# A change to a kernel

A Trainium2 kernel in Tile for eight cores. Each change is traced through the code before it is run; then its result is given, and at the end why.

## The inputs

From the reference program:

~~~python
D_MODEL = 1024
BATCH = 1
SEQ = 512
DEPTH = 2
CHUNK = 64
N_META = 16
META_PAD = CHUNK - N_META
N_A_LAYERS = DEPTH // 2
N_B_LAYERS = DEPTH - N_A_LAYERS
ROPE_THETA = 10000.0
NORM_EPS = 1e-6
NEG_INF = -1e30
RET_HEADS = 4
RET_QK_DIM = D_MODEL // RET_HEADS
RET_V_DIM = 2 * RET_QK_DIM
RET_QK_WIDTH = RET_HEADS * RET_QK_DIM
RET_VAL_WIDTH = RET_HEADS * RET_V_DIM
RET_IN_WIDTH = 2 * RET_QK_WIDTH + 2 * RET_VAL_WIDTH
SWA_HEAD_DIM = 64
SWA_Q_HEADS = D_MODEL // SWA_HEAD_DIM
SWA_KV_HEADS = 4
SWA_GROUP = SWA_Q_HEADS // SWA_KV_HEADS
SWA_WINDOW = 128
WINDOW_CHUNKS = SWA_WINDOW // CHUNK
KV_WIDTH = SWA_KV_HEADS * SWA_HEAD_DIM
N_GROUPS = 4
EXPERTS_PER_GROUP = 4
N_EXPERTS = N_GROUPS * EXPERTS_PER_GROUP
EXPERT_FF = 256
TOP_K_INNER = 2
kernel_name = "yoco_retention_swa_sink_hier_moe"
_drawn_inputs = setup_float32
def setup_float32(seed: int = 0) -> dict:
    key = jax.random.key(0)
    ks = jax.random.split(key, 24)
    f32 = jnp.float32
    def nrm(k, shape, fan_in):
        return jax.random.normal(k, shape, f32) * (fan_in ** -0.5)
    def gain(k, shape):
        return 1.0 + 0.02 * jax.random.normal(k, shape, f32)
    return {
        "x": jax.random.normal(ks[0], (BATCH, SEQ, D_MODEL), f32),
        "meta_tokens": jax.random.normal(ks[1], (N_META, D_MODEL), f32),
        "ret_norm": gain(ks[2], (N_A_LAYERS, D_MODEL)),
        "ret_w_in": nrm(ks[3], (N_A_LAYERS, D_MODEL, RET_IN_WIDTH), D_MODEL),
        "ret_w_out": nrm(ks[4], (N_A_LAYERS, RET_VAL_WIDTH, D_MODEL), RET_VAL_WIDTH),
        "kv_norm": gain(ks[5], (D_MODEL,)),
        "kv_w": nrm(ks[6], (D_MODEL, 2 * KV_WIDTH), D_MODEL),
        "kv_b": 0.02 * jax.random.normal(ks[7], (2 * KV_WIDTH,), f32),
        "swa_norm": gain(ks[8], (N_B_LAYERS, D_MODEL)),
        "swa_w_q": nrm(ks[9], (N_B_LAYERS, D_MODEL, SWA_Q_HEADS * SWA_HEAD_DIM), D_MODEL),
        "swa_b_q": 0.02 * jax.random.normal(ks[10], (N_B_LAYERS, SWA_Q_HEADS * SWA_HEAD_DIM), f32),
        "swa_sinks": 0.5 * jax.random.normal(ks[11], (N_B_LAYERS, SWA_Q_HEADS), f32),
        "swa_w_o": nrm(ks[12], (N_B_LAYERS, SWA_Q_HEADS * SWA_HEAD_DIM, D_MODEL), SWA_Q_HEADS * SWA_HEAD_DIM),
        "swa_b_o": 0.02 * jax.random.normal(ks[13], (N_B_LAYERS, D_MODEL), f32),
        "moe_norm": gain(ks[14], (DEPTH, D_MODEL)),
        "moe_w_group": nrm(ks[15], (DEPTH, D_MODEL, N_GROUPS), D_MODEL),
        "moe_w_router": nrm(ks[16], (DEPTH, D_MODEL, N_EXPERTS), D_MODEL),
        "moe_w_gate": nrm(ks[17], (DEPTH, N_EXPERTS, D_MODEL, EXPERT_FF), D_MODEL),
        "moe_w_up": nrm(ks[18], (DEPTH, N_EXPERTS, D_MODEL, EXPERT_FF), D_MODEL),
        "moe_w_down": nrm(ks[19], (DEPTH, N_EXPERTS, EXPERT_FF, D_MODEL), EXPERT_FF),
        "final_norm": gain(ks[20], (D_MODEL,)),
    }
def setup_float32(seed=0):
    import zlib
    import numpy as np
    out = dict(_drawn_inputs(seed))
    spreads = {}
    factors = {'kv_norm': 6.954,
     'swa_norm': 7.414,
     'swa_b_q': 5.684,
     'swa_sinks': 8.0,
     'final_norm': 8.7,
     'kv_b': 3.83,
     'swa_b_o': 8.0}
    for name, (base, spread) in spreads.items():
        noise = np.random.default_rng([zlib.crc32(name.encode()), seed]).standard_normal(out[name].shape)
        drawn = base * np.exp(spread * noise) if base else spread * noise
        out[name] = __import__('jax').numpy.asarray(drawn.astype(out[name].dtype))
    for name, factor in factors.items():
        out[name] = (out[name] * factor).astype(out[name].dtype)
    return out
def setup_inputs():
    return {k: jnp.asarray(v).astype(jnp.bfloat16) for k, v in setup_float32(0).items()}
~~~

## The kernel

This version passes the check below. Parts that the changes do not touch are left out, as marked.

~~~python
import contextlib
import numpy as np
import ml_dtypes
import concourse.bass as bass
from concourse import mybir
from concourse.kernels.custom_comms.operand import DstId, remote_transfer
from concourse.libnrt import (
    TRN2_NUM_CORES_PER_NODE,
    PhysicalAddress,
    get_dma_mask_from_physical,
    logical_to_physical_core_id,
)
DBG = {}
BF = mybir.dt.bfloat16
F16 = mybir.dt.float16
F32 = mybir.dt.float32
F32R = mybir.dt.float32r
AO = mybir.AluOpType
AF = mybir.ActivationFunctionType
AX = mybir.AxisListType
ALL = ("core_a", "core_b", "hbm")
GROUPS = [list(range(8))]
EPS = 1e-6
PAIR_ENGINES = 16
XO = (0, 128, 272, 400, 256)
def input_shard_spec():
    return {
        "moe_w_gate": (None, ALL, None, None),
        "moe_w_up": (None, ALL, None, None),
        "moe_w_down": (None, ALL, None, None),
    }
def _tables():
# ... lines 33 to 46 left out
    inv1 = np.tile(inv1, 4)
# ... lines 48 to 56 left out
def kernel(tc, ins, outs):
    nc = tc.nc
    out = outs[0]
    V, A, G, PE, SP = nc.vector, nc.scalar, nc.gpsimd, nc.tensor, nc.sync
# ... lines 61 to 70 left out
    hd = pid // 2
    hf = pid % 2
    def mm(o, l, r, st, sp, skip=False):
        PE.matmul(o, l, r, start=st, stop=sp, skip_group_check=skip)
    def coll(o, i, **kw):
        with tc.collective(replica_groups=GROUPS, shared_outs=[o], sems=1) as cc:
            (r,) = cc.sems
            inc = cc.remote_dma_broadcast_einops(o, i, remote_sem=r, **kw)
            cc.wait_inc(r, inc, acquire=[o])
    def coll2(outs_, ins_, **kw):
        with tc.collective(replica_groups=GROUPS, shared_outs=outs_, sems=len(outs_)) as cc:
            incs = [cc.remote_dma_broadcast_einops(o, i, remote_sem=r, **kw) for o, i, r in zip(outs_, ins_, cc.sems)]
            for o, r, inc in zip(outs_, cc.sems, incs):
                cc.wait_inc(r, inc, acquire=[o])
    def pair_exchange(T):
        with tc.collective(replica_groups=GROUPS, shared_outs=[T], sems=2) as cc:
# ... lines 87 to 106 left out
            cc.wait_inc(passed, ready.remote_sem_inc(), acquire=[T])
    def dbg(name, ap):
        if name in DBG:
            SP.dma_start(out=DBG[name][:], in_=ap)
    with (
        tc.sbuf_pool(name="cst", bufs=1) as cp,
        tc.sbuf_pool(name="wts", bufs=1) as wp,
        contextlib.ExitStack() as big,
    ):
        cur = []
        def bank(name, shape, dt=F32):
            return cur[-1].tile(shape, dt, name=name, tag="bank")
        nwarm = [0]
        def warm(n):
            nwarm[0] += 1
            ps = bank(f"warm{nwarm[0]}", [128, 512])
            for _ in range(n):
                tc.keep_in_program_order(PE.matmul(ps[:], wsrc[:, 0:128], wsrc[:], start=True, stop=True))
        def pin(ins):
            tc.keep_in_program_order(ins)
        def preload(func):
            tc.keep_in_program_order(nc.scalar.preload_act_table(func))
        wsrc = cp.tile([128, 512], BF, name="wsrc")
        V.memset(wsrc[:], 0.0)
        idb = cp.tile([128, 128], BF, name="idb")
        A.dma_start(out=idb[:], in_=t_idb[:, :])
        gr0 = cp.tile([8, 128], BF, name="gr0")
        A.dma_start(out=gr0[:], in_=ins["ret_norm"][0].rearrange("(k p) -> k p", p=128))
        idh = cp.tile([128, 128], F16, name="idh")
        graw = cp.tile([48, 128], BF, name="graw")
        gains = cp.tile([128, 7, 8], F32, name="gains")
        def gain(i, n, k0=0, k1=8):
            return gains[:, i, k0:k1].unsqueeze(2).to_broadcast([128, k1 - k0, n])
        ones_r = cp.tile([128, 128], F32R, name="ones_r")
        ones_f = cp.tile([128, 128], F32, name="ones_f")
        G.memset(ones_f[:], 1.0)
        G.tensor_copy(ones_r[:], ones_f[:])
        epsc = cp.tile([128, 1], F32, name="epsc")
        G.memset(epsc[:], EPS)
        ones_b = cp.tile([128, 128], BF, name="ones_b")
        G.memset(ones_b[:], 1.0)
        xo = cp.tile([66, 1024], BF, name="xo")
        h0T = cp.tile([128, 8, 66], F32, name="h0T", tag="hA")
        def moe_weights(i, after=None):
            wgs, wus, wds = [], [], []
            for e in range(2):
                wg = wp.tile([128, 8, 256], BF, name=f"wg{i}{e}", tag=f"wg{e}")
                wu = wp.tile([128, 8, 256], BF, name=f"wu{i}{e}", tag=f"wu{e}")
                wd = wp.tile([128, 2, 1024], BF, name=f"wd{i}{e}", tag=f"wd{e}")
# ... lines 156 to 163 left out
        def rms_rep(pool, hT, n, name):
            sq = pool.tile([128, 8, n], F32R, name=name + "_sq")
            A.activation(out=sq[:], in_=hT, func=AF.Square)
            ps = bank(name + "_ps", [128, n])
            for k in range(8):
                mm(ps[:], ones_r[:], sq[:, k, :], k == 0, k == 7)
            rm = pool.tile([128, n], F32, name=name + "_m")
            r = pool.tile([128, n], F32, name=name + "_r")
            A.activation(out=rm[:], in_=ps[:], func=AF.Sqrt, scale=1.0 / 1024, bias=epsc[:, 0:1])
            V.reciprocal(out=r[:], in_=rm[:])
            return sq, rm, r
        wrs = [cp.tile([128, 8, 20], BF, name=f"wr{i}") for i in range(2)]
        wrgs = [cp.tile([128, 8, 20], F32, name=f"wrg{i}") for i in range(2)]
        wkvv = wp.tile([128, 8, 256], BF, name="wkvv")
        w1 = wp.tile([128, 8, 1024], BF, name="w1")
        wk = wp.tile([128, 8, 256], BF, name="wk")
        wq = wp.tile([128, 8, 1024], BF, name="wq")
        def attention_operands(pool):
            kvb = cp.tile([1, 512], BF, name="kvb")
            SP.dma_start(out=kvb[:], in_=ins["kv_b"][:].unsqueeze(0))
            bq0 = pool.tile([1, 1024], BF, name="bq0")
            SP.dma_start(out=bq0[:], in_=ins["swa_b_q"][:, :])
            bk = cp.tile([1, 256], BF, name="bk")
            bq = cp.tile([1, 1024], BF, name="bq")
# ... lines 188 to 191 left out
            cs1 = cp.tile([128, 2, 66], F32, name="cs1")
            SP.dma_start(out=cs1[:], in_=t_cs1[bass.ds(pid, 1)].rearrange("a p c f -> (a p) c f"))
            mrow = cp.tile([128, 144], BF, name="mrow")
            SP.dma_start(out=mrow[:], in_=t_msk[bass.ds(pid, 1)].rearrange("a p f -> (a p) f"))
            sinkb = cp.tile([128, 8], BF, name="sinkb")
            sv = ins["swa_sinks"][0].rearrange("(g w) -> w g", w=2)
            for w in range(2):
                SP.dma_start(out=sinkb[64 * w : 64 * w + 64, :], in_=sv[w].unsqueeze(0).to_broadcast([64, 8]))
            return kvb, bk, bq, cs1, mrow, sinkb
        with tc.sbuf_pool(name="ret", bufs=1) as rp:
            QX = rp.tile([128, 2, 4, 2, 256], F16, name="QX")
            QM = rp.tile([128, 4, 2, 16], F16, name="QM")
            VS = rp.tile([128, 2, 8], F32, name="VS")
            G.memset(VS[:], 0.0)
            vh = [rp.tile([128, 256], F16, name=f"vh{b}") for b in range(5)]
            vl = [rp.tile([128, 256], F16, name=f"vl{b}") for b in range(5)]
            sg = rp.tile([128, 2, 528], F32, name="sg")
            sdh = [rp.tile([128, 512 - 128 * b if b < 4 else 528], F16, name=f"sdh{b}") for b in range(5)]
            sdl = [rp.tile([128, 512 - 128 * b if b < 4 else 528], F16, name=f"sdl{b}") for b in range(5)]
            wo = rp.tile([128, 16, 1024], BF, name="wo")
# ... lines 212 to 219 left out
            ):
                cur.append(pj)
                win = ins["ret_w_in"][0]
                def wcols(off, k0=0, k1=8):
                    return win[128 * k0 : 128 * k1, bass.ds(off, 256)].rearrange("(k p) f -> p k f", p=128)
                xs = jp.tile([128, 4, 1024], BF, name="xs")
                xm = jp.tile([16, 1024], BF, name="xm")
                xv = ins["x"][0].rearrange("(b p) d -> p b d", p=128)
                wq_ = jp.tile([128, 8, 256], BF, name="wq_", tag="wr0")
                wk_ = jp.tile([128, 8, 256], BF, name="wk_", tag="wr1")
                preload(AF.Sqrt)
                SP.dma_start(out=xs[:, :, 0:256], in_=xv[:, :, 0:256])
                A.dma_start(out=xm[:], in_=ins["meta_tokens"][:, :])
                SP.dma_start(out=wq_[:, 0:4, :], in_=wcols(hd * 256, 0, 4))
                A.dma_start(out=wk_[:, 0:4, :], in_=wcols(hd * 256 + 1024, 0, 4))
                SP.dma_start(out=xs[:, :, 256:512], in_=xv[:, :, 256:512])
                SP.dma_start(out=xs[:, :, 512:1024], in_=xv[:, :, 512:1024])
                SP.dma_start(out=wq_[:, 4:8, :], in_=wcols(hd * 256, 4, 8))
                A.dma_start(out=wk_[:, 4:8, :], in_=wcols(hd * 256 + 1024, 4, 8))
                idf = jp.tile([128, 128], F32, name="idf")
                SP.dma_start(out=idf[:], in_=t_idf[:, :])
                csw = jp.tile([128, 2, 272], F32, name="csw")
                SP.dma_start(out=csw[:], in_=t_cs0[:, :, bass.ds(hf * 256, 272)])
                wv_ = wp.tile([128, 8, 256], BF, name="wv_", tag="raw0")
                SP.dma_start(out=wv_[:], in_=wcols(hd * 512 + hf * 256 + 2048))
                wg_ = wp.tile([128, 8, 256], BF, name="wg_", tag="raw1")
                SP.dma_start(out=wg_[:], in_=wcols(hd * 512 + hf * 256 + 4096))
                dec = jp.tile([128, 512], F32, name="dec")
                SP.dma_start(out=dec[:], in_=t_dec[bass.ds(hd, 1)].rearrange("a p f -> (a p) f"))
                decm = jp.tile([16, 528], F32, name="decm")
                SP.dma_start(out=decm[:], in_=t_decm[bass.ds(hd, 1)].rearrange("a p f -> (a p) f"))
                for q in range(4):
                    SP.dma_start(out=wo[:, 4 * q : 4 * q + 4, :], in_=ins["ret_w_out"][0, 512 * q : 512 * q + 512, :].rearrange("(t p) d -> p t d", p=128))
                for i, src in enumerate((ins["moe_norm"][0], ins["moe_norm"][1], ins["kv_norm"], ins["swa_norm"][0], ins["final_norm"], ins["swa_b_o"][0])):
                    SP.dma_start(out=graw[8 * i : 8 * i + 8, :], in_=src[:].rearrange("(k p) -> k p", p=128))
                SP.dma_start(out=idh[:], in_=t_idh[:, :])
                for i in range(2):
                    SP.dma_start(out=wrs[i][:, :, 0:4], in_=ins["moe_w_group"][i].rearrange("(k p) e -> p k e", p=128))
                    SP.dma_start(out=wrs[i][:, :, 4:20], in_=ins["moe_w_router"][i].rearrange("(k p) e -> p k e", p=128))
                SP.dma_start(out=xo[0:64, :], in_=ins["x"][0, bass.ds(pid * 64, 64), :])
                SP.dma_start(out=xo[64:66, :], in_=ins["meta_tokens"][bass.ds(pid * 2, 2), :])
                XH = jp.tile([128, 8, 528], F16, name="XH")
                XL = jp.tile([128, 8, 528], F16, name="XL")
# ... lines 263 to 267 left out
                ss = jp.tile([128, 5], F32, name="ss")
                G.memset(ss[:], 1.0)
                pqk = [bank(f"pqk{j}", [128, 272]) for j in range(4)]
                for k in range(8):
                    sl = slice(128 * k, 128 * k + 128)
                    xt = xtp.tile([128, 528], BF, name=f"xt{k}", tag="xt")
# ... lines 274 to 288 left out
                rtk = jp.tile([128, 5], F32, name="rtk")
                A.activation(out=rtk[:], in_=ss[:], func=AF.Sqrt, scale=1.0 / 1024, bias=epsc[:, 0:1])
                V.reciprocal(out=rtk[:], in_=rtk[:])
                rrep = jp.tile([128, 528], F32, name="rrep")
                prr = xtp.tile([128, 512], F32, name="prr", tag="xt")
                prm = xtp.tile([128, 16], F32, name="prm", tag="xt")
                for b in range(5):
                    n = 128 if b < 4 else 16
                    dg = jp.tile([128, 128], F32, name=f"dg{b}", tag=f"dg{b}")
# ... lines 298 to 300 left out
                    else:
                        mm(prm[:], ones_f[0:16, :], dg[0:16, 0:16], True, True)
                A.copy(rrep[:, 0:256], prr[:, 0:256])
                A.copy(rrep[:, 256:272], prm[:])
                A.copy(rrep[:, 272:528], prr[:, 256:512])
                preload(AF.Silu)
                V.tensor_mul(csw[:], csw[:], rrep[:, win_].unsqueeze(1).to_broadcast([128, 2, 272]))
                x_, m_ = bass.ds(hf * 16, 256), bass.ds((1 - hf) * 256, 16)
                hx = bass.ds(hf, 1)
                for q in range(2):
                    f = jp.tile([128, 2, 272], F32, name=f"f{q}")
                    t = [jp.tile([128, 272], F32, name=f"t{q}{z}", tag=f"rt{z}") for z in range(2)]
                    p0, p1 = pqk[2 * q], pqk[2 * q + 1]
                    V.tensor_mul(f[:, 0, :], p0[:], csw[:, 0, :])
                    V.tensor_mul(t[0][:], p1[:], csw[:, 1, :])
# ... lines 316 to 318 left out
                    G.tensor_add(f[:, 1, :], f[:, 1, :], t[1][:])
                    for dst, src in ((lambda z: QX[:, hx, z, :, :].rearrange("p a m t -> p (a m) t"), f[:, :, x_]), (lambda z: QM[:, z, :, :], f[:, :, m_])):
                        A.copy(dst(2 * q), src)
                        V.tensor_sub(dst(2 * q + 1), src, dst(2 * q))
                pair_exchange(QX[:])
                vf = [jp.tile([128, 256], F32, name=f"vf{b}") for b in range(5)]
# ... lines 325 to 332 left out
                def after(x, *tiles):
                    for w in tiles:
                        G.tensor_copy(w[0:1, 0, 0:1], x)
                mw0 = moe_weights(0, VS[0:1, 0, 0:1])
                pg = [[bank(f"pg{m}{c}", [128, 272]) for c in range(2)] for m in range(2)]
                def gproj(m):
                    for i, X in enumerate((XH, XL)):
                        for k in range(8):
                            for c in range(2):
                                mm(pg[m][c][:, 0 : 272 - 16 * c], wg_[:, k, m * 128 : m * 128 + 128], X[:, k, 272 * c : 272 + 256 * c], i == 0 and k == 0, i == 1 and k == 7)
                    for c in range(2):
                        w = 272 - 16 * c
                        gx = jp.tile([128, 272], F32, name=f"gx{m}{c}", tag="gx", bufs=2)
                        V.tensor_mul(gx[:, 0:w], pg[m][c][:, 0:w], rrep[:, 272 * c : 272 * c + w])
                        A.activation(out=sg[:, m, 256 * c : 256 * c + 256], in_=gx[:, 0:256], func=AF.Silu)
                        if c == 0:
                            A.activation(out=sg[:, m, 512:528], in_=gx[:, 256:272], func=AF.Silu)
                gproj(0)
                passes = [(kx, qx, m) for kx, qx in ((2, 0), (2, 1), (3, 0)) for m in range(2)]
                for b in (0, 1, 2, 3, 4):
# ... lines 353 to 360 left out
                    def keys(kx, m):
                        return QM[:, kx, m, :] if b == 4 else QX[:, b // 2, kx, m, (b % 2) * 128 : (b % 2) * 128 + 128]
# ... lines 363 to 365 left out
                    sf = jp.tile([128, 528], F32, name=f"sf{b}", tag="sf", bufs=2)
# ... lines 367 to 378 left out
                vm = jp.tile([128, 2, 8], F32, name="vm")
                V.tensor_add(vm[:, 0, :], VS[:, 0, :], VS[:, 1, :])
                V.tensor_scalar(out=vm[:, 0, :], in0=vm[:, 0, :], scalar1=1.0 / 512, scalar2=None, op0=AO.mult)
                V.tensor_scalar(out=vm[:, 1, :], in0=vm[:, 0, :], scalar1=-1.0, scalar2=None, op0=AO.mult)
                for b in (4, 0, 1, 2, 3):
                    n = 128 if b < 4 else 16
                    A.activation(out=vh[b][0:n, :], in_=vf[b][0:n, :], func=AF.Identity, bias=vm[0:n, 1, b : b + 1])
                    V.scalar_tensor_tensor(out=vl[b][0:n, :], in0=vf[b][0:n, :], scalar=vm[0:n, 0, b : b + 1], in1=vh[b][0:n, :], op0=AO.subtract, op1=AO.subtract)
                raw = [wp.tile([128, 8, 256], BF, name=f"raw{n}", tag=f"raw{n % 2}") for n in range(2)]
                for n in range(2):
                    SP.dma_start(out=raw[n][:], in_=ins["swa_w_q"][0, :, 256 * n : 256 * n + 256].rearrange("(k p) f -> p k f", p=128))
                gp = xtp.tile([128, 48], BF, name="gp", tag="xt")
                PE.transpose(gp[:], graw[:], idb[0:48, 0:48])
                V.tensor_copy(gains[:, 1:7, :].rearrange("p g k -> p (g k)"), gp[:])
                for i in range(2):
                    G.tensor_mul(wrgs[i][:], wrs[i][:], gains[:, 1 + i, :].unsqueeze(2).to_broadcast([128, 8, 20]))
                cur.pop()
            cur.append(big.enter_context(tc.psum_pool(name="ps", bufs=8)))
            with tc.sbuf_pool(name="post", bufs=1) as op:
                kvb, bk, bq, cs1, mrow, sinkb = attention_operands(op)
                YS = op.tile([128, 8, 3, 66], F32, name="YS")
                sqo = op.tile([128, 2, 528], F32R, name="sqo")
                pom = bank("pom", [128, 2, 16])
                for m in range(2):
# ... lines 403 to 411 left out
                    for j, (vx, sx) in enumerate(passes):
                        mm(pom[:, m, :], vx[4][:, ms], sx[4][:, 512:528], j == 0, j == 2)
                    A.activation(out=sqo[:, m, 0:512], in_=po[:], func=AF.Square)
                    A.activation(out=sqo[:, m, 512:528], in_=pom[:, m, :], func=AF.Square)
                    V.tensor_mul(YS[:, :, m, 0:64], po[:].rearrange("p (r t) -> p r t", t=64), sg[:, m, 0:512].rearrange("p (r t) -> p r t", t=64))
                    V.tensor_mul(YS[:, :, m, 64:66], pom[:, m, :].rearrange("p (r t) -> p r t", t=2), sg[:, m, 512:528].rearrange("p (r t) -> p r t", t=2))
                pss = bank("pss", [128, 512])
                pssm = bank("pssm", [128, 16])
                for m in range(2):
                    mm(pss[:], ones_r[:], sqo[:, m, 0:512], m == 0, m == 1)
                for m in range(2):
                    mm(pssm[:], ones_r[:], sqo[:, m, 512:528], m == 0, m == 1)
                V.tensor_copy(YS[:, :, 2, 0:64], pss[:].rearrange("p (r t) -> p r t", t=64))
                V.tensor_copy(YS[:, :, 2, 64:66], pssm[:].rearrange("p (r t) -> p r t", t=2))
                preload(AF.Sqrt)
                YR = op.tile([128, 8, 3, 66], F32, name="YR")
                coll(YR[:], YS[:], rearrange="R p S a t -> S p R a t")
                x0 = bank("x0", [128, 8, 66], BF)
                for k in range(8):
                    PE.transpose(x0[:, k, :], xo[:, 128 * k : 128 * k + 128], idb[0:66, 0:66])
                V.tensor_copy(h0T[:], x0[:])
                warm(16)
                def load_raw(t, src):
                    SP.dma_start(out=t[:], in_=src.rearrange("(k p) f -> p k f", p=128))
                def order_q(n, t):
                    for h in range(2):
                        V.tensor_copy(wq[:].rearrange("p k (h u n i) -> p k h u n i", h=2, u=4, n=4)[:, :, h, :, n, :], t[:].rearrange("p k (u h i) -> p k h u i", u=4, h=2)[:, :, h])
                order_q(0, raw[0])
                order_q(1, raw[1])
                raw += [wp.tile([128, 8, 256], BF, name=f"raw{n}", tag=f"raw{n % 2}") for n in (2, 3)]
                after(YR[0:1, 0, 0, 0:1], raw[2], raw[3], w1, wkvv)
                for n in (2, 3):
                    load_raw(raw[n], ins["swa_w_q"][0, :, 256 * n : 256 * n + 256])
                load_raw(wkvv, ins["kv_w"][:, 256:512])
                wov = ins["swa_w_o"][0].rearrange("(nn b u d) m -> b d nn u m", nn=2, b=2, u=4)
                for b in range(2):
                    for nn in range(2):
                        SP.dma_start(out=w1[64 * b : 64 * b + 64, 4 * nn : 4 * nn + 4, :], in_=wov[b, :, nn])
                rs = op.tile([128, 4, 66], F32, name="rs")
                yrv = YR[:].rearrange("p (h j) a t -> p h j a t", j=2)
                V.tensor_add(rs[:], yrv[:, :, 0, 2, :], yrv[:, :, 1, 2, :])
                A.activation(out=rs[:], in_=rs[:], func=AF.Sqrt, scale=1.0 / 512, bias=epsc[:, 0:1])
                h1T = cp.tile([128, 8, 66], F32, name="h1T", tag="hB")
                yn = op.tile([128, 16, 66], F32, name="yn")
                yh = op.tile([128, 16, 66], F16, name="yh")
                yl = op.tile([128, 16, 66], F16, name="yl")
                ph = [bank(f"ph{i}", [128, 4, 66]) for i in range(2)]
                for h in range(4):
                    hs = slice(4 * h, 4 * h + 4)
                    V.reciprocal(out=rs[:, h, :], in_=rs[:, h, :])
                    V.tensor_mul(yn[:, hs, :].rearrange("p (j a) t -> p j a t", j=2), yrv[:, h, :, 0:2, :], rs[:, h, :].unsqueeze(1).unsqueeze(1).to_broadcast([128, 2, 2, 66]))
                    A.copy(yh[:, hs, :], yn[:, hs, :])
                    V.tensor_sub(yl[:, hs, :], yn[:, hs, :], yh[:, hs, :])
                    for k in range(8):
                        for v in range(4 * h, 4 * h + 4):
                            w = wo[:, v, k * 128 : k * 128 + 128]
                            mm(ph[k // 4][:, k % 4, :], w, yh[:, v, :], h == 0 and v == 0 and k % 4 == 0, False, skip=True)
                            mm(ph[k // 4][:, k % 4, :], w, yl[:, v, :], False, h == 3 and v == 15, skip=True)
                for i in range(2):
                    V.tensor_add(h1T[:, 4 * i : 4 * i + 4, :], ph[i][:], h0T[:, 4 * i : 4 * i + 4, :])
        dbg("h1T", h1T[:])
        def order_rest():
            order_q(2, raw[2])
            order_q(3, raw[3])
            wk0 = wp.tile([128, 8, 256], BF, name="raw4", tag="raw0")
            load_raw(wk0, ins["kv_w"][:, 0:256])
            for h in range(2):
                V.tensor_copy(wk[:].rearrange("p k (h n i) -> p k h n i", h=2, n=4)[:, :, h], wk0[:].rearrange("p k (n h i) -> p k h n i", n=4, h=2)[:, :, h])
        def moe(i, hT, n, mw, hout, nw=2, half_done=None):
            wgs, wus, wds = mw
            nh = 2 if n * 8 > 512 else 1
            rk = 8 // nh
            with tc.sbuf_pool(name=f"moe{i}", bufs=1) as mp:
                wrg = wrgs[i]
                tT = [mp.tile([128, 4, n], F16, name=f"tT{h}") for h in range(2)]
                TT = [mp.tile([128, 8, 4, n], F16, name=f"TT{h}") for h in range(2)]
                for h in range(2):
                    V.tensor_mul(tT[h][:], hT[:, 4 * h : 4 * h + 4, :], gain(1 + i, n, 4 * h, 4 * h + 4))
                coll2([t[:] for t in TT], [t[:] for t in tT], repeat="R p k t -> S p R k t")
                sq, _, r = rms_rep(mp, hT, n, "mn")
                RR = mp.tile([128, 8, n], F32, name="RR")
                coll(RR[:], r[:], repeat="R p t -> S p R t")
                pst = bank("pst", [n, 2])
                for k in range(8):
                    mm(pst[:], sq[:, k, :], ones_r[:, 0:2], k == 0, k == 7)
                pl = bank("pl", [n, 20])
                for k in range(8):
                    mm(pl[:], hT[:, k, :], wrg[:, k, :], k == 0, k == 7)
                warm(nw)
                rt = mp.tile([n, 1], F32, name="rt")
                A.activation(out=rt[:], in_=pst[:, 0:1], func=AF.Sqrt, scale=1.0 / 1024, bias=epsc[0:n, 0:1])
                preload(AF.Exp)
                V.reciprocal(out=rt[:], in_=rt[:])
                lg = mp.tile([n, 20], F32, name="lg")
                V.tensor_scalar(out=lg[:], in0=pl[:], scalar1=rt[:, 0:1], scalar2=None, op0=AO.mult)
                sc = mp.tile([n, 16], F32, name="sc")
                V.tensor_reduce(out=sc[:, 0:1], in_=lg[:, 0:4], axis=AX.X, op=AO.max)
                V.tensor_scalar(out=sc[:, 1:2], in0=sc[:, 0:1], scalar1=-1.0, scalar2=None, op0=AO.mult)
                eg = mp.tile([n, 4], F32, name="eg")
                A.activation(out=eg[:], in_=lg[:, 0:4], func=AF.Exp, bias=sc[:, 1:2], accum_out=sc[:, 2:3])
                pen = mp.tile([n, 4], F32, name="pen")
                V.tensor_scalar(out=pen[:], in0=lg[:, 0:4], scalar1=sc[:, 0:1], scalar2=-1e30, op0=AO.is_lt, op1=AO.mult)
                el = mp.tile([n, 16], F32, name="el")
                V.tensor_add(el[:].rearrange("p (g e) -> p g e", e=4), lg[:, 4:20].rearrange("p (g e) -> p g e", e=4), pen[:].unsqueeze(2).to_broadcast([n, 4, 4]))
                t8 = mp.tile([n, 8], F32, name="t8")
# ... lines 517 to 524 left out
                g1 = mp.tile([n, 16], F32, name="g1")
                g2 = mp.tile([n, 16], F32, name="g2")
                V.tensor_scalar(out=g1[:], in0=el[:], scalar1=t8[:, 0:1], scalar2=sc[:, 7:8], op0=AO.is_equal, op1=AO.mult)
                V.tensor_scalar(out=g2[:], in0=el[:], scalar1=t8[:, 1:2], scalar2=sc[:, 8:9], op0=AO.is_equal, op1=AO.mult)
                gt = mp.tile([n, 16], F16, name="gt")
                V.tensor_add(gt[:], g1[:], g2[:])
                hid = mp.tile([128, 4, 8, n], F16, name="hid")
                def keep(ix, ins):
                    if ix > 1:
                        pin(ins)
                def up(ix):
                    e, sl = ix // 2, slice(ix % 2 * 128, ix % 2 * 128 + 128)
                    pa = [bank(f"pa{ix}{c}", [128, rk, n]) for c in range(nh)]
                    pu = [bank(f"pu{ix}{c}", [128, rk, n]) for c in range(nh)]
                    for h in range(2):
                        for w_, p_ in ((wgs[e], pa), (wus[e], pu)):
                            for k in range(4 * h, 4 * h + 4):
                                for c in range(nh):
                                    mm(p_[c][:], w_[:, k, sl], TT[h][:, rk * c : rk * c + rk, k % 4, :], k == 0, k == 7)
                    for c in range(nh):
                        cr = slice(rk * c, rk * c + rk)
                        s_ = mp.tile([128, rk, n], F16, name=f"s{ix}{c}", tag="s_", bufs=2)
                        keep(ix, V.tensor_mul(s_[:], pa[c][:], RR[:, cr, :]))
                        s2 = mp.tile([128, rk, n], F16, name=f"s2{ix}{c}", tag="s2", bufs=2)
                        A.activation(out=s2[:], in_=s_[:], func=AF.Silu)
                        if ix > 1:
                            V.tensor_mul(s2[:], s2[:], GR[:, cr, e, :])
                        keep(ix, V.tensor_mul(hid[:, ix, cr, :], s2[:], pu[c][:]))
                def gates(ix):
                    for c in range(nh):
                        cr = slice(rk * c, rk * c + rk)
                        pin(V.tensor_mul(hid[:, ix, cr, :], hid[:, ix, cr, :], GR[:, cr, ix // 2, :]))
                up(0)
                GS = mp.tile([128, 16, n], F16, name="GS")
                for c0, c1 in ((0, 7), (7, 14), (14, 16)):
                    pgr = bank(f"pgr{c0}", [128, c1 - c0, n])
                    for e in range(c0, c1):
                        mm(pgr[:, e - c0, :], gt[:, e : e + 1].to_broadcast([n, 128]), idh[0:n, 0:n], True, True)
                    A.copy(GS[:, c0:c1, :], pgr[:])
                GR = mp.tile([128, 8, 2, n], F16, name="GR")
                coll(GR[:], GS[:].rearrange("p (s e) t -> p s e t", e=2), rearrange="R p S e t -> S p R e t")
                up(1)
                gates(0)
                gates(1)
                up(2)
                if i == 0:
                    order_rest()
                up(3)
                preload(AF.Sqrt)
                P0 = [mp.tile([128, 8, 4, n], F16, name=f"P0{h}") for h in range(2)]
                PR = [mp.tile([128, 8, 4, n], F16, name=f"PR{h}") for h in range(2)]
                groups = ((0, 1, 2), (3,), (4,), (5,), (6,), (7,)) if nh == 2 else ((0, 1, 2, 3), (4,), (5,), (6,), (7,))
                for ks in groups:
                    py = {(k, c): bank(f"py{k}{c}", [128, rk, n]) for k in ks for c in range(nh)}
# ... lines 579 to 602 left out
        with tc.sbuf_pool(name="att", bufs=1) as ap:
            h2T = cp.tile([128, 8, 66], F32, name="h2T", tag="hA")
            hk = ap.tile([128, 8, 66], F16, name="hk")
            hq = ap.tile([128, 8, 64], F16, name="hq")
            pkv = bank("pkv", [128, 4, 66])
            pqs = [bank(f"pqa{z}", [128, 4, 64]) for z in range(2)]
            def kv_part(h):
                for k in range(4 * h, 4 * h + 4):
                    for j in range(4):
                        sl = slice(j * 128, j * 128 + 128)
                        mm(pkv[:, j, :], wk[:, k, sl] if j < 2 else wkvv[:, k, j * 128 - 256 : j * 128 - 128], hk[:, k, :], k == 0 and j == 0, False, skip=True)
            def q_part(z, h):
                for y, j in enumerate((2 * z, 2 * z + 1, 4 + 2 * z, 5 + 2 * z)):
                    for k in range(4 * h, 4 * h + 4):
                        mm(pqs[z][:, y, :], wq[:, k, j * 128 : j * 128 + 128], hq[:, k, :], k == 0 and y == 0, False, skip=True)
            def half_done(h):
                sl = slice(4 * h, 4 * h + 4)
                V.tensor_mul(hk[:, sl, :], h2T[:, sl, :], gain(3, 66, 4 * h, 4 * h + 4))
                V.tensor_mul(hq[:, sl, :], h2T[:, sl, 0:64], gain(4, 64, 4 * h, 4 * h + 4))
                kv_part(h)
                if h == 0:
                    q_part(0, 0)
                    q_part(1, 0)
            moe(0, h1T, 66, mw0, h2T, half_done=half_done)
            dbg("h2T", h2T[:])
            _, rm2, r2 = rms_rep(ap, h2T[:], 66, "an")
            rmh = ap.tile([1, 66], F16, name="rmh")
            A.copy(rmh[:], rm2[0:1, :])
            preload(AF.Exp)
            csr1 = ap.tile([128, 2, 66], F32, name="csr1")
            V.tensor_mul(csr1[:], cs1[:], r2[:].unsqueeze(1).to_broadcast([128, 2, 66]))
            hb = ap.tile([128, 8, 64], F32, name="hb")
            G.tensor_add(hb[:], h2T[:, :, 0:64], gain(6, 64))
            for j in range(4):
                sl = slice(j * 128, j * 128 + 128)
                mm(pkv[:, j, :], bk[0:1, sl] if j < 2 else kvb[0:1, sl], rmh[0:1, 0:66], False, True, skip=True)
            KV = ap.tile([128, 4, 66], F16, name="KV")
            def rope(dst, ps, n_u, n_t, scale, tag):
                c_ = csr1[:, 0, 0:n_t].unsqueeze(1).to_broadcast([128, n_u, n_t])
                s_ = csr1[:, 1, 0:n_t].unsqueeze(1).to_broadcast([128, n_u, n_t])
                t = [ap.tile([128, n_u, n_t], F32, name=f"rt{tag}{z}") for z in range(4)]
                a_, b_ = ps[:, 0:n_u, :], ps[:, n_u : 2 * n_u, :]
                for z, (src, tab) in enumerate(((a_, c_), (b_, s_), (b_, c_), (a_, s_))):
                    V.scalar_tensor_tensor(out=t[z][:], in0=src, scalar=scale, in1=tab, op0=AO.mult, op1=AO.mult)
                V.tensor_sub(dst[:, 0], t[0][:], t[1][:])
                V.tensor_add(dst[:, 1], t[2][:], t[3][:])
            V.tensor_mul(KV[:, 2:4, :], pkv[:, 2:4, :], r2[:].unsqueeze(1).to_broadcast([128, 2, 66]))
            rope(KV[:, 0:2, :].unsqueeze(2), pkv, 1, 66, 1.0, "k")
            KVA = ap.tile([128, 8, 4, 66], F16, name="KVA")
# ... lines 652 to 654 left out
            bnd = ap.tile([128, 4, 144], F16, name="bnd")
# ... lines 656 to 658 left out
            Q = ap.tile([128, 8, 64], F16, name="Q")
# ... lines 660 to 665 left out
            vtm = ap.tile([128, 2, 256], F16, name="vtm")
# ... lines 667 to 671 left out
            mx = ap.tile([128, 8], F32, name="mx")
            nmx = ap.tile([128, 8], F32, name="nmx")
            es = ap.tile([128, 8], F32, name="es")
            Pm = ap.tile([128, 8, 144], F16, name="Pm")
            sm = ap.tile([128, 8], F32, name="sm")
# ... lines 677 to 680 left out
            PT = ap.tile([128, 8, 128], F16, name="PT")
            PTm = ap.tile([128, 8, 128], F16, name="PTm")
# ... lines 683 to 717 left out
            oT = ap.tile([128, 8, 64], F16, name="oT")
            for n in range(4):
                b, nn = n % 2, n // 2
                o = po[b][64 * b : 64 * b + 64, nn * 256 : nn * 256 + 256]
                mm(o, vtm[:, 0, n * 64 : n * 64 + 64], PT[:, 2 * n : 2 * n + 2, :].rearrange("p a c -> p (a c)"), True, False)
                mm(o, vtm[:, 1, n * 64 : n * 64 + 64], PTm[:, 2 * n : 2 * n + 2, :].rearrange("p a c -> p (a c)"), False, True)
            A.copy(oT[0:64, :, :], po[0][0:64, :].rearrange("p (a c) -> p a c", c=64))
            V.tensor_copy(oT[64:128, :, :], po[1][64:128, :].rearrange("p (a c) -> p a c", c=64))
            h3T = cp.tile([128, 8, 66], F32, name="h3T", tag="hB")[:, :, 0:64]
            for h in range(2):
                pw = bank(f"pw{h}", [128, 4, 64])
                for k in range(4):
                    for t in range(8):
                        mm(pw[:, k, :], w1[:, t, 512 * h + k * 128 : 512 * h + k * 128 + 128], oT[:, t, :], t == 0, t == 7)
                V.tensor_add(h3T[:, 4 * h : 4 * h + 4, :], pw[:], hb[:, 4 * h : 4 * h + 4, :])
        dbg("h3T", h3T)
        h4T = cp.tile([128, 8, 66], F32, name="h4T", tag="hA")[:, :, 0:64]
        moe(1, h3T, 64, mw1, h4T)
        with tc.sbuf_pool(name="fin", bufs=1) as fp:
            fg = fp.tile([128, 8, 64], F16, name="fg")
            V.tensor_mul(fg[:], h4T, gain(5, 64))
            sq = fp.tile([128, 8, 64], F32R, name="fsq")
            A.activation(out=sq[:], in_=h4T, func=AF.Square)
            pst = bank("fpst", [64, 2])
            for k in range(8):
                mm(pst[:], sq[:, k, :], ones_r[:, 0:2], k == 0, k == 7)
            rt = fp.tile([64, 1], F32, name="frt")
            A.activation(out=rt[:], in_=pst[:, 0:1], func=AF.Sqrt, scale=1.0 / 1024, bias=epsc[0:64, 0:1])
            V.reciprocal(out=rt[:], in_=rt[:])
            pf = bank("pf", [64, 8, 128], F16)
            for k in range(8):
                PE.transpose(pf[:, k, :], fg[:, k, :], idh[:])
            fo = [fp.tile([64, 512], BF, name=f"fo{h}") for h in range(2)]
            FA = [fp.tile([64, 8, 512], BF, name=f"FA{h}") for h in range(2)]
            for h in range(2):
                V.tensor_scalar(out=fo[h][:], in0=pf[:, 4 * h : 4 * h + 4, :].rearrange("t k p -> t (k p)"), scalar1=rt[:, 0:1], scalar2=None, op0=AO.mult)
            coll2([t[:] for t in FA], [t[:] for t in fo], repeat="R t d -> S t R d")
            for h in range(2):
                SP.dma_start(out=out[0].rearrange("(r t) d -> t r d", t=64)[:, :, 512 * h : 512 * h + 512], in_=FA[h][:])
~~~

## The check

Each version is built for the chip and then run in the instruction-level simulator with its race detector on. The run must end, and the outputs must be finite and agree with the reference within bounds. A version can fail by a data race, a semaphore race, a deadlock, NaN or inf, wrong values, a read of memory that it has not written, or a refusal by the build. The simulator fills memory that was never written with NaN and refuses most reads of bytes that still belong to an earlier tile. Tile gives a tile its slot at its first write; tiles of one tag take their slots in the order in which the code first writes them, while other ready work may be reordered; a deadlock over slots is found when the kernel is built. The race detector takes semaphore waits and drains, with what follows from them, as order. Queue order serves between TensorE's matmuls and transposes, except in the row-tile case below; on another engine it does not order a compute instruction's write after an earlier compute instruction's read, whatever the distance. It also counts as data races, when nothing orders them, two engines on one PSUM bank and 32-partition quadrant, reads included; two matmuls from different row tiles of one tiling mode into one bank and quadrant; and two Pool instructions in which different Q7 cores both read or both write the same 16 partitions, the cores being counted from each operand's start partition. A wait on an engine's compute instruction covers its earlier compute instructions. Most reads of SBUF or PSUM bytes last written under another tensor's name are refused, padding included.

## Change 1, to the kernel above

~~~diff
--- before.py
+++ after.py
@@ -198,6 +198,14 @@
             for w in range(2):
                 SP.dma_start(out=sinkb[64 * w : 64 * w + 64, :], in_=sv[w].unsqueeze(0).to_broadcast([64, 8]))
             return kvb, bk, bq, cs1, mrow, sinkb
+        def raw_tile(name, i):
+            return wp.tile([128, 2112], BF, name=name, tag=f"raw{i}")[:, 0:2048].rearrange("p (k f) -> p k f", k=8)
+        def tokens(i, n):
+            tT = [cp.tile([128, 4, 66], F16, name=f"tT{i}{h}", tag=f"tT{h}")[:, :, 0:n] for h in range(2)]
+            TT = [wp.tile([128, 2112], F16, name=f"TT{i}{h}", tag=f"raw{h}")[:, 0 : 32 * n].rearrange("p (r k t) -> p r k t", r=8, k=4) for h in range(2)]
+            return tT, TT
+        def scale_tokens(i, h, tT, hT, n):
+            V.tensor_mul(tT[h], hT[:, 4 * h : 4 * h + 4, 0:n], gain(1 + i, n, 4 * h, 4 * h + 4))
         with tc.sbuf_pool(name="ret", bufs=1) as rp:
             QX = rp.tile([128, 2, 4, 2, 256], F16, name="QX")
             QM = rp.tile([128, 4, 2, 16], F16, name="QM")
@@ -240,10 +248,10 @@
                 SP.dma_start(out=idf[:], in_=t_idf[:, :])
                 csw = jp.tile([128, 2, 272], F32, name="csw")
                 SP.dma_start(out=csw[:], in_=t_cs0[:, :, bass.ds(hf * 256, 272)])
-                wv_ = wp.tile([128, 8, 256], BF, name="wv_", tag="raw0")
-                SP.dma_start(out=wv_[:], in_=wcols(hd * 512 + hf * 256 + 2048))
-                wg_ = wp.tile([128, 8, 256], BF, name="wg_", tag="raw1")
-                SP.dma_start(out=wg_[:], in_=wcols(hd * 512 + hf * 256 + 4096))
+                wv_ = raw_tile("wv_", 0)
+                SP.dma_start(out=wv_, in_=wcols(hd * 512 + hf * 256 + 2048))
+                wg_ = raw_tile("wg_", 1)
+                SP.dma_start(out=wg_, in_=wcols(hd * 512 + hf * 256 + 4096))
                 dec = jp.tile([128, 512], F32, name="dec")
                 SP.dma_start(out=dec[:], in_=t_dec[bass.ds(hd, 1)].rearrange("a p f -> (a p) f"))
                 decm = jp.tile([16, 528], F32, name="decm")
@@ -384,9 +392,9 @@
                     n = 128 if b < 4 else 16
                     A.activation(out=vh[b][0:n, :], in_=vf[b][0:n, :], func=AF.Identity, bias=vm[0:n, 1, b : b + 1])
                     V.scalar_tensor_tensor(out=vl[b][0:n, :], in0=vf[b][0:n, :], scalar=vm[0:n, 0, b : b + 1], in1=vh[b][0:n, :], op0=AO.subtract, op1=AO.subtract)
-                raw = [wp.tile([128, 8, 256], BF, name=f"raw{n}", tag=f"raw{n % 2}") for n in range(2)]
+                raw = [raw_tile(f"raw{n}", n) for n in range(2)]
                 for n in range(2):
-                    SP.dma_start(out=raw[n][:], in_=ins["swa_w_q"][0, :, 256 * n : 256 * n + 256].rearrange("(k p) f -> p k f", p=128))
+                    SP.dma_start(out=raw[n], in_=ins["swa_w_q"][0, :, 256 * n : 256 * n + 256].rearrange("(k p) f -> p k f", p=128))
                 gp = xtp.tile([128, 48], BF, name="gp", tag="xt")
                 PE.transpose(gp[:], graw[:], idb[0:48, 0:48])
                 V.tensor_copy(gains[:, 1:7, :].rearrange("p g k -> p (g k)"), gp[:])
@@ -421,7 +429,7 @@
                     mm(pss[:], ones_r[:], sqo[:, m, 0:512], m == 0, m == 1)
                 for m in range(2):
                     mm(pssm[:], ones_r[:], sqo[:, m, 512:528], m == 0, m == 1)
-                V.tensor_copy(YS[:, :, 2, 0:64], pss[:].rearrange("p (r t) -> p r t", t=64))
+                A.copy(YS[:, :, 2, 0:64], pss[:].rearrange("p (r t) -> p r t", t=64))
                 V.tensor_copy(YS[:, :, 2, 64:66], pssm[:].rearrange("p (r t) -> p r t", t=2))
                 preload(AF.Sqrt)
                 YR = op.tile([128, 8, 3, 66], F32, name="YR")
@@ -432,62 +440,63 @@
                 V.tensor_copy(h0T[:], x0[:])
                 warm(16)
                 def load_raw(t, src):
-                    SP.dma_start(out=t[:], in_=src.rearrange("(k p) f -> p k f", p=128))
+                    SP.dma_start(out=t, in_=src.rearrange("(k p) f -> p k f", p=128))
                 def order_q(n, t):
                     for h in range(2):
-                        V.tensor_copy(wq[:].rearrange("p k (h u n i) -> p k h u n i", h=2, u=4, n=4)[:, :, h, :, n, :], t[:].rearrange("p k (u h i) -> p k h u i", u=4, h=2)[:, :, h])
+                        V.tensor_copy(wq[:].rearrange("p k (h u n i) -> p k h u n i", h=2, u=4, n=4)[:, :, h, :, n, :], t.rearrange("p k (u h i) -> p k h u i", u=4, h=2)[:, :, h])
                 order_q(0, raw[0])
                 order_q(1, raw[1])
-                raw += [wp.tile([128, 8, 256], BF, name=f"raw{n}", tag=f"raw{n % 2}") for n in (2, 3)]
+                raw += [raw_tile(f"raw{n}", n - 2) for n in (2, 3)]
                 after(YR[0:1, 0, 0, 0:1], raw[2], raw[3], w1, wkvv)
                 for n in (2, 3):
                     load_raw(raw[n], ins["swa_w_q"][0, :, 256 * n : 256 * n + 256])
-                load_raw(wkvv, ins["kv_w"][:, 256:512])
+                load_raw(wkvv[:], ins["kv_w"][:, 256:512])
                 wov = ins["swa_w_o"][0].rearrange("(nn b u d) m -> b d nn u m", nn=2, b=2, u=4)
                 for b in range(2):
                     for nn in range(2):
                         SP.dma_start(out=w1[64 * b : 64 * b + 64, 4 * nn : 4 * nn + 4, :], in_=wov[b, :, nn])
+                order_q(2, raw[2])
+                order_q(3, raw[3])
+                wk0 = raw_tile("wk0", 0)
+                load_raw(wk0, ins["kv_w"][:, 0:256])
+                for h in range(2):
+                    V.tensor_copy(wk[:].rearrange("p k (h n i) -> p k h n i", h=2, n=4)[:, :, h], wk0.rearrange("p k (n h i) -> p k h n i", n=4, h=2)[:, :, h])
+                tT0, TT0 = tokens(0, 66)
+                yrv = YR[:].rearrange("p (h j) a t -> p h j a t", j=2)
+                h1T = cp.tile([128, 8, 66], F32, name="h1T", tag="hB")
                 rs = op.tile([128, 4, 66], F32, name="rs")
-                yrv = YR[:].rearrange("p (h j) a t -> p h j a t", j=2)
-                V.tensor_add(rs[:], yrv[:, :, 0, 2, :], yrv[:, :, 1, 2, :])
-                A.activation(out=rs[:], in_=rs[:], func=AF.Sqrt, scale=1.0 / 512, bias=epsc[:, 0:1])
-                h1T = cp.tile([128, 8, 66], F32, name="h1T", tag="hB")
-                yn = op.tile([128, 16, 66], F32, name="yn")
                 yh = op.tile([128, 16, 66], F16, name="yh")
                 yl = op.tile([128, 16, 66], F16, name="yl")
-                ph = [bank(f"ph{i}", [128, 4, 66]) for i in range(2)]
                 for h in range(4):
                     hs = slice(4 * h, 4 * h + 4)
+                    v4 = lambda ap: ap.rearrange("p (j a) t -> p j a t", j=2)
+                    pin(A.copy(v4(yh[:, hs, :]), yrv[:, h, :, 0:2, :]))
+                    pin(V.tensor_sub(v4(yl[:, hs, :]), yrv[:, h, :, 0:2, :], v4(yh[:, hs, :])))
+                    if h == 0:
+                        V.tensor_add(rs[:], yrv[:, :, 0, 2, :], yrv[:, :, 1, 2, :])
+                        A.activation(out=rs[:], in_=rs[:], func=AF.Sqrt, scale=1.0 / 512, bias=epsc[:, 0:1])
                     V.reciprocal(out=rs[:, h, :], in_=rs[:, h, :])
-                    V.tensor_mul(yn[:, hs, :].rearrange("p (j a) t -> p j a t", j=2), yrv[:, h, :, 0:2, :], rs[:, h, :].unsqueeze(1).unsqueeze(1).to_broadcast([128, 2, 2, 66]))
-                    A.copy(yh[:, hs, :], yn[:, hs, :])
-                    V.tensor_sub(yl[:, hs, :], yn[:, hs, :], yh[:, hs, :])
-                    for k in range(8):
-                        for v in range(4 * h, 4 * h + 4):
-                            w = wo[:, v, k * 128 : k * 128 + 128]
-                            mm(ph[k // 4][:, k % 4, :], w, yh[:, v, :], h == 0 and v == 0 and k % 4 == 0, False, skip=True)
-                            mm(ph[k // 4][:, k % 4, :], w, yl[:, v, :], False, h == 3 and v == 15, skip=True)
-                for i in range(2):
-                    V.tensor_add(h1T[:, 4 * i : 4 * i + 4, :], ph[i][:], h0T[:, 4 * i : 4 * i + 4, :])
+                    for i in range(2):
+                        ph = bank(f"ph{h}{i}", [128, 4, 66])
+                        for k in range(4):
+                            for v in range(4 * h, 4 * h + 4):
+                                w = wo[:, v, 512 * i + k * 128 : 512 * i + k * 128 + 128]
+                                mm(ph[:, k, :], w, yh[:, v, :], v == 4 * h, False)
+                                mm(ph[:, k, :], w, yl[:, v, :], False, v == 4 * h + 3)
+                        c = slice(4 * i, 4 * i + 4)
+                        pc = op.tile([128, 4, 66], F32, name=f"pc{h}{i}", tag="pc", bufs=2)
+                        V.tensor_mul(pc[:], ph[:], rs[:, h, :].unsqueeze(1).to_broadcast([128, 4, 66]))
+                        V.tensor_add(h1T[:, c, :], pc[:], (h0T if h == 0 else h1T)[:, c, :])
+                        if h == 3:
+                            scale_tokens(0, i, tT0, h1T, 66)
         dbg("h1T", h1T[:])
-        def order_rest():
-            order_q(2, raw[2])
-            order_q(3, raw[3])
-            wk0 = wp.tile([128, 8, 256], BF, name="raw4", tag="raw0")
-            load_raw(wk0, ins["kv_w"][:, 0:256])
-            for h in range(2):
-                V.tensor_copy(wk[:].rearrange("p k (h n i) -> p k h n i", h=2, n=4)[:, :, h], wk0[:].rearrange("p k (n h i) -> p k h n i", n=4, h=2)[:, :, h])
-        def moe(i, hT, n, mw, hout, nw=2, half_done=None):
+        def moe(i, hT, n, tT, TT, mw, hout, nw=2, half_done=None):
             wgs, wus, wds = mw
             nh = 2 if n * 8 > 512 else 1
             rk = 8 // nh
             with tc.sbuf_pool(name=f"moe{i}", bufs=1) as mp:
                 wrg = wrgs[i]
-                tT = [mp.tile([128, 4, n], F16, name=f"tT{h}") for h in range(2)]
-                TT = [mp.tile([128, 8, 4, n], F16, name=f"TT{h}") for h in range(2)]
-                for h in range(2):
-                    V.tensor_mul(tT[h][:], hT[:, 4 * h : 4 * h + 4, :], gain(1 + i, n, 4 * h, 4 * h + 4))
-                coll2([t[:] for t in TT], [t[:] for t in tT], repeat="R p k t -> S p R k t")
+                coll2(TT, tT, repeat="R p k t -> S p R k t")
                 sq, _, r = rms_rep(mp, hT, n, "mn")
                 RR = mp.tile([128, 8, n], F32, name="RR")
                 coll(RR[:], r[:], repeat="R p t -> S p R t")
@@ -567,8 +576,6 @@
                 gates(0)
                 gates(1)
                 up(2)
-                if i == 0:
-                    order_rest()
                 up(3)
                 preload(AF.Sqrt)
                 P0 = [mp.tile([128, 8, 4, n], F16, name=f"P0{h}") for h in range(2)]
@@ -623,7 +630,7 @@
                 if h == 0:
                     q_part(0, 0)
                     q_part(1, 0)
-            moe(0, h1T, 66, mw0, h2T, half_done=half_done)
+            moe(0, h1T, 66, tT0, TT0, mw0, h2T, half_done=half_done)
             dbg("h2T", h2T[:])
             _, rm2, r2 = rms_rep(ap, h2T[:], 66, "an")
             rmh = ap.tile([1, 66], F16, name="rmh")
@@ -724,31 +731,32 @@
             A.copy(oT[0:64, :, :], po[0][0:64, :].rearrange("p (a c) -> p a c", c=64))
             V.tensor_copy(oT[64:128, :, :], po[1][64:128, :].rearrange("p (a c) -> p a c", c=64))
             h3T = cp.tile([128, 8, 66], F32, name="h3T", tag="hB")[:, :, 0:64]
+            tT1, TT1 = tokens(1, 64)
             for h in range(2):
                 pw = bank(f"pw{h}", [128, 4, 64])
                 for k in range(4):
                     for t in range(8):
                         mm(pw[:, k, :], w1[:, t, 512 * h + k * 128 : 512 * h + k * 128 + 128], oT[:, t, :], t == 0, t == 7)
                 V.tensor_add(h3T[:, 4 * h : 4 * h + 4, :], pw[:], hb[:, 4 * h : 4 * h + 4, :])
-        dbg("h3T", h3T)
-        h4T = cp.tile([128, 8, 66], F32, name="h4T", tag="hA")[:, :, 0:64]
-        moe(1, h3T, 64, mw1, h4T)
-        with tc.sbuf_pool(name="fin", bufs=1) as fp:
+                scale_tokens(1, h, tT1, h3T, 64)
+            h4T = cp.tile([128, 8, 66], F32, name="h4T", tag="hA")[:, :, 0:64]
+            fp = ap
+            fo = [fp.tile([64, 512], BF, name=f"fo{h}") for h in range(2)]
+            FA = [fp.tile([64, 8, 512], BF, name=f"FA{h}") for h in range(2)]
             fg = fp.tile([128, 8, 64], F16, name="fg")
+            sq = fp.tile([128, 8, 64], F32R, name="fsq")
+            rt = fp.tile([64, 1], F32, name="frt")
+            moe(1, h3T, 64, tT1, TT1, mw1, h4T)
             V.tensor_mul(fg[:], h4T, gain(5, 64))
-            sq = fp.tile([128, 8, 64], F32R, name="fsq")
             A.activation(out=sq[:], in_=h4T, func=AF.Square)
             pst = bank("fpst", [64, 2])
             for k in range(8):
                 mm(pst[:], sq[:, k, :], ones_r[:, 0:2], k == 0, k == 7)
-            rt = fp.tile([64, 1], F32, name="frt")
             A.activation(out=rt[:], in_=pst[:, 0:1], func=AF.Sqrt, scale=1.0 / 1024, bias=epsc[0:64, 0:1])
             V.reciprocal(out=rt[:], in_=rt[:])
             pf = bank("pf", [64, 8, 128], F16)
             for k in range(8):
                 PE.transpose(pf[:, k, :], fg[:, k, :], idh[:])
-            fo = [fp.tile([64, 512], BF, name=f"fo{h}") for h in range(2)]
-            FA = [fp.tile([64, 8, 512], BF, name=f"FA{h}") for h in range(2)]
             for h in range(2):
                 V.tensor_scalar(out=fo[h][:], in0=pf[:, 4 * h : 4 * h + 4, :].rearrange("t k p -> t (k p)"), scalar1=rt[:, 0:1], scalar2=None, op0=AO.mult)
             coll2([t[:] for t in FA], [t[:] for t in fo], repeat="R t d -> S t R d")
~~~

### Trace

**Step 1, hunks.**
- Adds `raw_tile` (2112 BF16, 4224 B, tags raw0/raw1), `tokens` (tT in `cp`, TT in the raw slots) and `scale_tokens`.
- `wv_`, `wg_`, `raw0`, `raw1` become views.
- The `pss` copy moves to ScalarE.
- `order_rest` moves before the output projection. That projection multiplies unnormalized YR, uses one bank per (h, i), scales by `rs` afterwards through `pc` (2 slots), and scales tokens at h == 3.
- `moe` receives tT and TT. `order_rest` leaves the `moe` body.
- Layer 1 tokens are scaled per half, `fin` is folded into `ap`, and moe(1) runs inside `att`.

**Step 2, raw slots.** Is any tile of a tag written out of turn? For raw0 the first writes are `wv_`, `raw0`, `raw2` (Pool copy in `after`), `wk0`, TT00, TT10. For raw1 they are `wg_`, `raw1`, `raw3`, TT01, TT11. Each predecessor's last reader comes earlier in the code: `order_q(0, raw[0])` before `after(...)`, `order_q(2, raw[2])` before `load_raw(wk0, ...)`, and the `wk` copies before `coll2(TT, tT, ...)`. TT0 is last read by `up(3)` in moe(0), before moe(1). The chain YR, `after`, raw2 load, order_q, wk0 load, wk copy, TT0 never points back to the YR exchange. No cycle.

**Step 3, view sizes.** A raw view is 0:2048 = 8·256, all loaded by its DMA. TT0 is 32·66 = 2112 = 8·4·66. TT1 is 32·64 = 2048. Are 64 stale elements read in TT1? `TT[h][:, rk * c : rk * c + rk, k % 4, :]` stays inside the rearranged 2048, which eight senders fill with 4·64 each. tT1 is [128,4,66] cut to 0:64, and both `scale_tokens` and the broadcast use that cut. No unwritten column is read.

**Step 4, remote writes into a reused slot.** Could a peer write TT00 while `wk0` is still being read here? The output is named in `shared_outs=outs_` and acquired by `cc.wait_inc(r, inc, acquire=[o])`, the form used for YR, RR and GR. The write is thus a declared write of TT00, so the slot must be released by wk0's readers. TT0 and tT0 are ordinary tiles whose next owners wait likewise. The partial view for TT1 adds no bytes outside its tile. tT1's source rows step 66 elements with 64 contiguous, a three-dimensional pattern with dim 0 as partitions.

**Step 5, `pss` copy.** ScalarE may read PSUM. `pss` and `pssm` are separate bank tiles, so ScalarE on one and VectorE on the other share no bank. Output is F32 into YS columns 0:64, the other copy takes 64:66, and the collective depends on both. Copy is in every activation set, per the Trainium skill's "ScalarE: Activation LUTs".

**Step 6, projection algebra.** `rs[:, h, :]` comes from an all-ones matmul, so it has one value per token on every partition. It does not depend on contraction row p or on v within head h. So Σ_v w·(y·rs) = rs·Σ_v w·y for v in 4h..4h+3. The eight blocks are w columns 512i + 128k: i=0,k=0 gives 0:128, i=1,k=3 gives 896:1024, as before.
h=0: h1T = pc + h0T. h=1,2,3: h1T += pc, an in-place elementwise update over the same elements. All four heads are counted once.

**Step 7, accumulation groups.** For h=0, k=0: v=0 yh has start True, then yl False; the last is v=3 yl with stop True. That is eight matmuls. Group k=1 starts only after k=0 stops, so its bit clear leaves finished data intact, as the Trainium skill's "PSUM — Partial Sum Buffer" says bits are cleared, not data. At h=3, v=12 starts and v=15 stops. A bank holds 4·66·4 = 1056 B. Eight `ph` tiles in eight rotating slots are each read by one multiply, so a slot frees without needing a later tile.

**Step 8, rs and split.** Is `rs` used before it is made? The h==0 branch does add and Sqrt before `V.reciprocal(out=rs[:, h, :], ...)`. `preload(AF.Sqrt)` stands earlier. The copy and subtraction views are [128,2,2,66] on both sides. Unnormalized yh in F16: overflow needs above 65504. Unit-scale x and weights give q·k of order 16, sums of order hundreds, and gates of a few: thousands at most. The residual yl preserves precision. `pc` has two slots, written then read in order.

**Step 9, tokens.** `scale_tokens(0, i, tT0, h1T, 66)` follows the last add of half i, with gain row 1. Layer 1 uses `gain(2, 64, ...)` after the h3T half. These equal the removed multiplies. `gains` 1:7 is filled before `post`. h2T, h4T and h3T keep tags hA/hB in write order.

**Step 10, space at `att` plus moe.** New in `ap`: fo 2048, FA 16384, fg 1024, fsq 2048, frt 4 = 21508 B. moe loses 2·528 + 2·4224 = 9504 B. Outer pools are about 91.2 kB, `att` visible plus new roughly 50 kB, moe about 33 kB: near 175 kB, under about 212,800 B.

**Step 11, space at `jp`.** Printed tiles before the change: cp 16164, wp 73728, rp 57856, jp 65000 = 212748 B if outer pools reserve tiles declared later. The change adds 256 (raw) + 1056 (tT) = 1312, giving 214060, above the limit of about 212,800. But this counts 6528 B of `cp` tiles (kvb through sinkb, h1T) first declared after `jp` closes, and tT is declared there too. If they take room only then, the total is 206476 before unprinted tiles. The previous total leaves just about 80 B for every tile in the omitted `jp` lines and for padding. The printed lines do not settle which accounting holds; this stays an open risk.

**Step 12, final block.** fo, FA, fg, sq and rt are written after moe(1) and live in `ap` to the end. `bank` uses the outer pool. FA's reads are filled by coll2. Moving `wk0` early also keeps `wk` ready before `kv_part`. Pinned copies and subtractions follow their inputs in the code.

**Step 13, weighing.** No race, stale read or wrong term was found. The riskiest access is the peers' write of TT00 into wk0's slot, closed by `shared_outs=outs_` with the declared tile and its slot release. The remaining doubt is the `jp` byte total. The forecast is a pass.

Verdict before the run: it passes the check (chance of passing: 77 in 100).

### Result

The version was refused by the build.

~~~text
ValueError: Not enough space for pool "proj" with 63.5 kb per partition, max_allocated=0 in MemoryType.SB. There was 62.1875 kb per partition left
Pool allocated at kernel.py:269
~~~

## Trying a fix

Step 11 found this. Pool "proj" needs 63.5 kb and finds 62.1875 kb, 1344 B short: 256 B for raw0/raw1 plus two `tT` tags padded to 544 B. The repair must recover 1344 B; sharing one slot between `f0` and `f1` frees 2176 B.

~~~diff
--- before.py
+++ after.py
@@ -317,5 +317,5 @@
                 hx = bass.ds(hf, 1)
                 for q in range(2):
-                    f = jp.tile([128, 2, 272], F32, name=f"f{q}")
+                    f = jp.tile([128, 2, 272], F32, name=f"f{q}", tag="frot")
                     t = [jp.tile([128, 272], F32, name=f"t{q}{z}", tag=f"rt{z}") for z in range(2)]
                     p0, p1 = pqk[2 * q], pqk[2 * q + 1]
~~~

The printed `jp` tiles sum to exactly 65024 B, the refused 63.5 kb. One slot for `f` lowers that to 62848 B against 63680 B left, 832 B spare. `f1` is first written after the printed copies and subtractions of `f0`, and nothing in that loop makes them wait for `f1`, so no cycle appears. The `post`, `att` and moe pools have ample room by count. The moved collectives and views have not yet been run, which is the main risk. Chance of passing: 75 in 100.

The patched version passed the check.

The run confirms that the build places every pool and that the moved collectives and views pass together; no hunk was tested alone, and the patched version was not run on a chip. The patch cures the fault. It gives up the separate slots of `f0` and `f1`, so the second rotation's writes wait for the first's reads. That "nothing in that loop" makes those reads wait for `f1` was likely, since three of its lines are left out.

## Why change 1 failed

Pools open together must fit in one partition, and a pool's tiles count in full for every pool placed above it, even tiles first written later. The first half is in the message. The second follows from it and the passing kernel: the change leaves the needs of "proj" and `rp` as they were, so the kernel above had at least 63.5 kb left there. The change therefore took at least 1344 B, of which the wider raw tiles give only 256 B; the other 1088 B are the `tT` tiles, first written later. Before the change, the token tiles lived in the `moe` pools, opened after the projection closed, and the raw tiles were narrower, so the projection just fitted.

On a chip. The build refuses this version, so no program exists and nothing reaches a chip.

The trace in hindsight. Step 11 reached the fault and then let it go. It counted 214060 B with late-declared `cp` tiles included, which is above the limit of about 212,800. It set that aside with "The printed lines do not settle which accounting holds", and step 13 forecast a pass.

The assumption left unchecked was that tiles such as kvb and h1T might take room only after the projection pool closes. The printed nesting speaks against it: `cp` and `wp` are opened first and stay open beneath `rp` and `jp`, so a lower pool needs its full size fixed beforehand, as the byte count above shows.

On that accounting the step's own figure for the passing kernel left about 80 B before padding, against 1312 B of unpadded growth. Padding only adds to what is used, so it could not close that gap, and the true margin was zero.

Step 10 checked space in the later phase, where a large allowance remained. The tight phase was the projection. The patched version changed only a slot there and passed, which bears out the byte total as the one fault the check met.

To carry over. When a change adds or widens tiles in long-lived pools, add the padded growth to the fullest phase nested inside them, even if the new tiles are first used later. A total over the limit under the likelier accounting should decide the forecast.
